# A change to a kernel

A Trainium2 kernel in raw Bass. Each change is traced through the code before it is run; then its result is given, and at the end why.

## The inputs

From the reference program:

~~~python
D_MODEL = 1024
BATCH = 1
SEQ = 512
DEPTH = 2
DEC_BATCH = 8
DEC_SEQ = 8
PAST_LEN = 256
PAGE_SIZE = 128
N_MIXERS = 2
N_A_LAYERS = (DEPTH + 1) // 2
N_B_LAYERS = DEPTH // 2
A_HEADS = 8
A_KDIM = 128
A_VDIM = 256
A_QK_WIDTH = A_HEADS * A_KDIM
A_V_WIDTH = A_HEADS * A_VDIM
A_CHUNK = 32
B_GROUPS = ((128, 1), (512, 4), (2048, 16))
B_HEADS_PER_GROUP = 4
B_HEAD_DIM = 128
B_N_HEADS = len(B_GROUPS) * B_HEADS_PER_GROUP
B_WIDTH = B_N_HEADS * B_HEAD_DIM
B_QBLOCK = 128
ROPE_THETA = 10000.0
EPS = 1e-6
kernel_name = 'hgrn2_dilated_swa_adaln_decode_step'
_drawn_inputs = setup_inputs
def setup_inputs(seed: int = 0) -> dict:
    key = jax.random.key(seed)
    ks = jax.random.split(key, 24)
    nrm = jax.random.normal
    f32 = jnp.float32
    Hg, hd = B_HEADS_PER_GROUP, B_HEAD_DIM
    return {
        'x_prompt': nrm(ks[0], (BATCH, SEQ, D_MODEL), f32),
        'x_sample': nrm(ks[1], (DEC_BATCH, DEC_SEQ, D_MODEL), f32),
        'state_hgrn': 0.5 * nrm(ks[2], (N_A_LAYERS, DEC_BATCH, A_HEADS, A_KDIM, A_VDIM), f32),
        'cache_kv_w128': nrm(ks[3], (N_B_LAYERS, DEC_BATCH, min(128, PAST_LEN), 2, Hg, hd), f32),
        'cache_kv_w512': nrm(ks[4], (N_B_LAYERS, DEC_BATCH, min(512, PAST_LEN), 2, Hg, hd), f32),
        'cache_kv_w2048': nrm(ks[5], (N_B_LAYERS, DEC_BATCH, min(2048, PAST_LEN), 2, Hg, hd), f32),
        'c_prompt': nrm(ks[6], (BATCH, D_MODEL), f32),
        'c_sample': nrm(ks[7], (DEC_BATCH, D_MODEL), f32),
        'norm_w': 1.0 + 0.01 * nrm(ks[8], (DEPTH, D_MODEL), f32),
        'ada_w': 0.5 * D_MODEL ** -0.5 * nrm(ks[9], (DEPTH, D_MODEL, 3 * D_MODEL), f32),
        'ada_b': 0.01 * nrm(ks[10], (DEPTH, 3 * D_MODEL), f32),
        'a_lower_bounds': 0.1 * nrm(ks[11], (DEPTH, A_QK_WIDTH), f32),
        'a_w_in': D_MODEL ** -0.5 * nrm(ks[12], (N_A_LAYERS, D_MODEL, 2 * A_QK_WIDTH + 2 * A_V_WIDTH), f32),
        'a_b_f': 0.1 * nrm(ks[13], (N_A_LAYERS, A_QK_WIDTH), f32),
        'a_g_norm_w': 1.0 + 0.01 * nrm(ks[14], (N_A_LAYERS, A_VDIM), f32),
        'a_w_out': A_V_WIDTH ** -0.5 * nrm(ks[15], (N_A_LAYERS, A_V_WIDTH, D_MODEL), f32),
        'b_w_in': D_MODEL ** -0.5 * nrm(ks[16], (N_B_LAYERS, D_MODEL, 4 * B_WIDTH), f32),
        'b_q_norm_w': 1.0 + 0.01 * nrm(ks[17], (N_B_LAYERS, B_HEAD_DIM), f32),
        'b_k_norm_w': 1.0 + 0.01 * nrm(ks[18], (N_B_LAYERS, B_HEAD_DIM), f32),
        'b_w_out': B_WIDTH ** -0.5 * nrm(ks[19], (N_B_LAYERS, B_WIDTH, D_MODEL), f32),
    }
def setup_inputs(seed=0):
    import zlib
    import numpy as np
    out = dict(_drawn_inputs(seed))
    spreads = {}
    factors = {'cache_kv_w128': 5.913,
     'cache_kv_w512': 8.0,
     'cache_kv_w2048': 8.0,
     'norm_w': 5.781,
     'a_g_norm_w': 8.0,
     'b_q_norm_w': 8.0,
     'b_k_norm_w': 8.0,
     'a_b_f': 3.167}
    for name, (base, spread) in spreads.items():
        noise = np.random.default_rng([zlib.crc32(name.encode()), seed]).standard_normal(out[name].shape)
        drawn = base * np.exp(spread * noise) if base else spread * noise
        out[name] = __import__('jax').numpy.asarray(drawn.astype(out[name].dtype))
    for name, factor in factors.items():
        out[name] = (out[name] * factor).astype(out[name].dtype)
    return out
~~~

## The kernel

This version passes the check below. Parts that the changes do not touch are left out, as marked.

~~~python
from contextlib import ExitStack
import numpy as np
import concourse.bass as bass
from concourse import mybir
F32 = mybir.dt.float32
F32R = mybir.dt.float32r
U8 = mybir.dt.uint8
ALU = mybir.AluOpType
ACT = mybir.ActivationFunctionType
AX_X = mybir.AxisListType.X
P = 128
D = 1024
KD = D // P
TP = 512
DB, DS = 8, 8
TS = DB * DS
T = TP + TS
HT = T // 2
# ... lines 19 to 23 left out
AH, ADK, ADV = 8, 128, 256
# ... lines 25 to 40 left out
KVS = 5
# ... lines 42 to 46 left out
def constants():
# ... lines 48 to 51 left out
    reset = np.ones((1, T), np.float32)
# ... lines 53 to 84 left out
    return out
def sample_keys(g):
    if g == 0:
        return PAST - 128 + np.arange(128)
    if g == 1:
        return np.arange(PAST)
    i, n = np.arange(P) // 16, np.arange(P) % 16
    return 16 * n + i
class Count:
    def __init__(self, eng, sem):
        self.eng, self.sem, self.n = eng, sem, 0
    def __call__(self, ins):
        self.n += 1
        ins.then_inc(self.sem, 1)
        self.eng.wait_ge(self.sem, self.n)
def program(nc, I, O):
    with ExitStack() as ctx:
        def sb(name, shape, dt=F32, stack=ctx):
            return stack.enter_context(nc.sbuf_tensor(name, shape, dt))
        def sem(name):
            return ctx.enter_context(nc.semaphore(name))
        raw = sb("raw", [P, RAWS, HALF])
        w_hi = sb("w_hi", [P, SPLITS, HALF], F32R)
        w_lo = sb("w_lo", [P, SPLITS, HALF], F32R)
        h_hi = sb("h_hi", [P, KD, T + TS], F32R)
        h_lo = sb("h_lo", [P, KD, T], F32R)
        h_flat = [h[:].rearrange("p k t -> p (k t)") for h in (h_hi, h_lo)]
        in_place = ExitStack()
        oz_low = sb("oz_low", [P, 2 * AH, T], F32R, stack=in_place)
# ... lines 114 to 120 stand in the diff
        NPAR = sum(n for _, n in PARAMS)
        params = sb("params", [P, NPAR])
        lb = sb("lb", [P, 2, AH])
        at_par = lambda i: params[:, sum(n for _, n in PARAMS[:i]):sum(n for _, n in PARAMS[:i + 1])]
        adab = at_par(0).rearrange("p (l m) -> p l m", l=2)
        normw = at_par(1).rearrange("p (l m) -> p l m", l=2)
        lbr = at_par(2).rearrange("p (l h) -> p l h", l=2)
        bf, gw = at_par(3), at_par(4)
        amp = sb("amp", [P, KD, NC_])
        xpark = nc.dram_tensor("xpark", (P, KD * T), F32, kind="Internal").ap()
        PJ = ctx.enter_context(nc.psum_tensor("PJ", [P, 4, 512], F32))
        X = ctx.enter_context(nc.psum_tensor("X", [P, 4, 512], F32))
        ada_banks = (X[:, 3, :], PJ[:, 3, :])
        ada_t0 = X[:, 3, 0:16 * NC_].rearrange("p (m n) -> p m n", n=NC_)
        WARM = 12
        FIRST_ADA = ((0, X[:, 2, :]), (2, PJ[:, 3, :]), (1, X[:, 2, :]), (3, X[:, 0, :]))
        s_const, s_x, s_c = sem("s_const"), [sem("s_x0"), sem("s_x1")], sem("s_c")
        s_ident, s_fold = sem("s_ident"), sem("s_fold")
        act_ch, dve_ch, pool_ch = sem("act_ch"), sem("dve_ch"), sem("pool_ch")
        raw_in = [sem(f"raw_in{i}") for i in range(RAWS)]
        raw_split = sem("raw_split")
        raw_used = sem("raw_used")
        hi_done = sem("hi_done")
        pj_ready = sem("pj_ready")
        pj_read = [sem("pj_read0"), sem("pj_read1")]
        ones_done, c_sig, c_silu, c_t, c_sb = (sem(x) for x in "ones_done c_sig c_silu c_t c_sb".split())
        x_t, x_sb = sem("x_t"), sem("x_sb")
        ada_done, amp_done = sem("ada_done"), sem("amp_done")
        adr_done, adt_done = sem("adr_done"), sem("adt_done")
        n_sq, n_ms, n_r, n_xr, n_lo = (sem(f"n_{x}") for x in "sq ms r xr lo".split())
        parked, unparked = sem("parked"), sem("unparked")
# ... lines 152 to 158 stand in the diff
        up_ready, up_read, os_ready, os_done = sem("up_ready"), sem("up_read"), sem("os_ready"), sem("os_done")
        ua_ready, ua_read, ub_read = sem("ua_ready"), sem("ua_read"), sem("ub_read")
        orow_ready, orow_done = sem("orow_ready"), sem("orow_done")
        op_ready, sq_done, ms_ready, ms_read, r_done, fin_done = (
            sem(x) for x in "op_ready sq_done ms_ready ms_read r_done fin_done".split())
        s0_in, s0_out, sp_out = [sem("s0_in0"), sem("s0_in1")], [sem("s0_out0"), sem("s0_out1")], sem("sp_out")
        lb_in, lb_exp = sem("lb_in"), sem("lb_exp")
        a_const, tab_done = sem("a_const"), sem("tab_done")
        a_rr, a_xn, a_cos, a_rot, rows_done = (sem(x) for x in "a_rr a_xn a_cos a_rot rows_done".split())
        k_out, v_out = [sem("k_out0"), sem("k_out1")], sem("v_out")
        qkt_ready, qkt_read = sem("qkt_ready"), sem("qkt_read")
        v0_t, v0_done = sem("v0_t"), sem("v0_done")
        za_sig = sem("za_sig")
        s_ready, s_mask, s_max, s_exp = sem("s_ready"), sem("s_mask"), sem("s_max"), sem("s_exp")
        c_in, w_exp, p_scaled = sem("c_in"), sem("w_exp"), sem("p_scaled")
        pt_ready, pt_read, o_ready, o_read = sem("pt_ready"), sem("pt_read"), sem("o_ready"), sem("o_read")
        kv_in = [sem(f"kv_in{i}") for i in range(KVS)]
        kc_t, kc_read, st_ready, qs_done = sem("kc_t"), sem("kc_read"), sem("st_ready"), sem("qs_done")
        prow_done, os_turned = sem("prow_done"), sem("os_turned")
        ss_ready, ss_mask, ss_max, ss_exp = sem("ss_ready"), sem("ss_mask"), sem("ss_max"), sem("ss_exp")
        cs_in, ws_exp, ps_scaled = sem("cs_in"), sem("ws_exp"), sem("ps_scaled")
        pts_ready, pts_read, os1_ready, os1_read, vc_used = (
            sem(x) for x in "pts_ready pts_read os1_ready os1_read vc_used".split())
        parked1, unparked1, y_t, y_read = (sem(x) for x in "parked1 unparked1 y_t y_read".split())
        y_out = [sem("y_out0"), sem("y_out1")]
        n_hx = sem("n_hx")
        par_in, par_t, par_done = sem("par_in"), sem("par_t"), sem("par_done")
        swap_in, swap_out, swap_read = sem("swap_in"), sem("swap_out"), sem("swap_read")
        low_out, seq_xn = sem("low_out"), sem("seq_xn")
# ... lines 188 to 274 left out
        def split_hi(key):
# ... lines 276 to 278 left out
            if i >= SPLITS:
# ... lines 280 to 282 left out
                elif old[0] == "out0" and old[2] == 0:
                    act.wait_ge(half_out, old[1] + 1)
# ... lines 285 to 289 left out
        def split_lo(key):
# ... lines 291 to 294 left out
            dve.tensor_tensor(w_lo[:, i % SPLITS, 0:size], raw[:, n % RAWS, 0:size],
                              w_hi[:, i % SPLITS, 0:size].bitcast(F32), ALU.subtract).then_inc(raw_split, 1)
# ... lines 297 to 302 left out
        def pj(t, n=HT):
# ... lines 304 to 306 left out
        def project_T(t, key, ks=range(KD), cut=HT):
# ... lines 308 to 345 left out
        def project_ada(n, bank):
# ... lines 347 to 349 left out
            for k in range(KD):
                q = k % 4 * 32
                last = nc.tensor.matmul(PJ[q:q + 32, bank, n % 4 * P:n % 4 * P + P], scT[:, k, :], w[:, k, :],
# ... lines 353 to 386 left out
                last.then_inc(pre_used, 1)
        def turn_late_ada(pe):
            pe.wait_ge(adr_done, 3 * KD // 2)
            for q in range(4):
                last = pe.transpose(X[:, 3, q * P:(q + 1) * P], late_adr[:, q * P:(q + 1) * P], ident[:])
            last.then_inc(adt_done, 1)
        def read_late_ada(chain):
            dve = nc.vector
            dve.wait_ge(adt_done, 3 * KD // 2)
            groups = X[:, 3, :].rearrange("p (m q n) -> p m n q", q=4, n=32)
            chain(dve.tensor_reduce(out=late_sum, in_=groups[:, :, 0:NC_, :], axis=AX_X, op=ALU.add))
            read_ada(1, 5 * 4, 6 * 4, late_sum)
        def read_ada(layer, m0, m1, src):
            nc.vector.tensor_tensor(ada[:, layer, m0:m1, :], src,
                                    adab[:, layer, m0:m1].unsqueeze(2).to_broadcast([P, m1 - m0, NC_]),
                                    ALU.add).then_inc(ada_done, 1)
        def read_ada_chunk(chain, c):
            nc.vector.wait_ge(adt_done, c + 1)
            groups = ada_banks[c // 11].rearrange("p (m q n) -> p m n q", q=4, n=32)
            chain(nc.vector.tensor_reduce(out=adsum[:], in_=groups[:, :, 0:NC_, :], axis=AX_X, op=ALU.add))
            read_ada(c // 6, c % 6 * 4, c % 6 * 4 + 4, adsum[:])
        def make_amp(layer, k0, k1):
            nc.vector.scalar_tensor_tensor(out=amp[:, k0:k1], in0=ada[:, layer, KD + k0:KD + k1, :], scalar=1.0,
                                           in1=normw[:, layer, k0:k1].unsqueeze(2).to_broadcast([P, k1 - k0, NC_]),
                                           op0=ALU.add, op1=ALU.mult).then_inc(amp_done, 1)
        def norm_pe(sq, slot):
            pe = nc.tensor
            if slot == 0:
                pe.wait_ge(sq_sum, 3 + KD - 2)
# ... lines 416 to 426 stand in the diff
        def norm_square(eng, xT, sq, k):
            if k >= 2:
                eng.wait_ge(sq_sum, 3 + k - 1)
            slot = min(k, 1)
            pairs = ((quarters(sq[:, slot, 0:TP]), perm(xT[:, k, 0:TP])), (sq[:, slot, TP:T], xT[:, k, TP:T]))
            for out, x in pairs:
                if eng is nc.scalar:
                    ins = eng.activation(out, x, ACT.Square)
                else:
                    ins = eng.tensor_tensor(out, x, x, ALU.mult)
            ins.then_inc(n_sq, 1)
        def add_square(sq, k):
            dve = nc.vector
            dve.wait_ge(n_sq, KD + k + 1)
            if k >= 2:
                dve.wait_ge(sq_sum, 3 + k - 1)
            dve.tensor_tensor(sq[:, 0, :], sq[:, 0, :], sq[:, 1, :], ALU.add).then_inc(sq_sum, 1)
        def second_norm_act(act, chain):
            def inverse_root(e, t0, t1):
                act.wait_ge(n_ms, 5 + 2 + e)
                chain(act.activation(rn1[:, t0:t1], X[:, e, 0:t1 - t0], ACT.Ln, bias=eps[:, 0:1], scale=1.0 / D))
                act.activation(rnp[:, t0:t1], rn1[:, t0:t1], ACT.Exp, scale=-0.5).then_inc(n_r, 1)
            for e, (t0, t1) in enumerate(FIRST_HALVES):
                inverse_root(e, t0, t1)
            for n, (k, t0, t1) in enumerate(NORM_PARTS):
                act.wait_ge(n_xr, KD + n + 1)
                act.activation(h_hi[:, k, t0:t1], xa[:, k, t0:t1], ACT.Identity, bias=ada[:, 1, k, 0:1]).then_inc(n_hx, 1)
                if n == 4:
                    inverse_root(2, TP, T)
# ... lines 456 to 469 left out
        def second_norm_dve(dve, chain):
# ... lines 471 to 473 left out
            def low(n):
                k, t0, t1 = NORM_PARTS[n]
                dve.wait_ge(n_hx, KD + n + 1)
                dve.scalar_tensor_tensor(out=h_lo[:, k, t0:t1], in0=xa[:, k, t0:t1], scalar=ada[:, 1, k, 0:1],
                                         in1=h_hi[:, k, t0:t1].bitcast(F32), op0=ALU.add, op1=ALU.subtract).then_inc(n_lo, 1)
            dve.wait_ge(n_xs, KD)
            for n in range(2):
                dve.wait_ge(n_r, 2 + n)
                scale_x(n)
            for n in range(2, KD + 1):
                dve.wait_ge(n_xr, KD + n - 1)
                low(n - 2)
                scale_x(n)
            dve.wait_ge(n_xr, 2 * KD + 1)
            low(KD - 1)
            dve.wait_ge(n_r, 4)
            chain(dve.tensor_tensor(xa[:, :, TP:T], xa[:, :, TP:T],
                                    rnp[:, TP:T].unsqueeze(1).to_broadcast([P, KD, TS]), ALU.mult))
            xs = xa[:, :, TP:T].rearrange("p k (b t) -> p k b t", b=DB)
            dve.tensor_tensor(xs, xs, ada[:, 1, 0:KD, 1:].unsqueeze(3).to_broadcast([P, KD, DB, DS]),
                              ALU.add).then_inc(n_hs, 1)
            low(KD)
            dve.wait_ge(n_hx, 2 * KD + 2)
            for low_seqs in (h_lo[:, :, TP:T], h_hi[:, :, T:T + TS]):
                ins = dve.tensor_tensor(low_seqs, xa[:, :, TP:T], h_hi[:, :, TP:T].bitcast(F32), ALU.subtract)
            ins.then_inc(n_lo, 1)
        def x_turned(k):
            return PJ[:, 2 * (k % 2), :], PJ[:, 2 * (k % 2) + 1, 0:TS]
        def first_norm_pe(n):
            pe = nc.tensor
            if n < 3:
                pe.wait_ge(sq_sum, n + 1)
            else:
# ... lines 507 to 513 stand in the diff
            for k in range(KD):
                if k == KD // 2:
                    pe.wait_ge(s_x[1], 16)
                if k >= 2:
                    pe.wait_ge(x_sb, k - 1)
                rows, seqs = x_turned(k)
                for t in range(CH):
                    pe.transpose(rows[:, t * P:(t + 1) * P], x_row[:, t, k * P:(k + 1) * P], ident[:])
                pe.transpose(seqs, x_row[0:TS, CH, k * P:(k + 1) * P], ident[0:TS, 0:TS]).then_inc(x_t, 1)
                if k == 3:
                    pe.wait_ge(par_in, 16 * len(PARAMS))
                    pe.transpose(X[:, 2, 0:NPAR], par_rows, ident[0:NPAR, 0:NPAR]).then_inc(par_t, 1)
                if k == 4:
                    pe.wait_ge(ones_done, 3)
                    first_norm_pe(0)
                if k == 6:
                    first_norm_pe(1)
                if k == 5:
                    pe.wait_ge(c_sb, 1)
                    pe.wait_ge(par_done, 1)
                    first_ada(0)
            first_norm_pe(2)
            first_norm_pe(3)
            first_norm_pe(4)
            pe.wait_ge(s_fold, 16)
            pe.wait_ge(x_sb, KD)
            first_ada(1)
# ... lines 541 to 547 stand in the diff
                    first_ada(2)
                if k == 1:
                    pe.wait_ge(n_r, 1)
                    first_ada(3)
                    turn_ada(adr0[:, 1], 2, ada_t0[:, 4:8])
                    turn_ada(adr0[:, 3], 3, ada_t0[:, 12:16])
        def first_tickets(pe, k):
            pe.wait_ge(n_hx, k + 1)
            pe.wait_ge(n_lo, k + 1)
            for t in range(2):
                pe.wait_ge(raw_split, t + 1)
                wh, wl = parts_of(("w", 0, t))
                for i, (a, b) in enumerate(((wh, h_hi), (wh, h_lo), (wl, h_hi))):
                    for e in range(2):
                        last = pe.matmul(PJ[:, 2 * t + e, 0:HT], a[:, k, :], b[:, k, e * HT:(e + 1) * HT],
                                         start=(k == 0 and i == 0), stop=(k == KD - 1 and i == 2))
                if k == KD - 1:
                    last.then_inc(pj_ready, 1)
        def first_act(act, chain):
            act.wait_ge(ones_done, 2)
            logs_and_exps()
            for k in range(KD):
                if k == 6:
                    split_hi(("w", 0, 0))
                act.wait_ge(x_sb, k + 1)
                if k >= 4:
                    act.wait_ge(n_ms, (k - 2) // 2)
                act.activation(nsq[:, k % 4, :], xT[:, k, :], ACT.Square).then_inc(n_sq, 1)
            act.wait_ge(n_ms, 5)
            chain(act.activation(halves(rn[:]), X[:, 0:2, 0:HT], ACT.Ln, bias=eps[:, 0:1], scale=1.0 / D))
# ... lines 578 to 592 left out
        def first_dve(dve, chain):
            def scale_x(k):
                dve.tensor_tensor(oz[:, k, 0:TP], xT[:, k, 0:TP], rn[:, 0:TP], ALU.mult).then_inc(n_xr, 1)
            def low(k):
                dve.wait_ge(n_hx, k + 1)
                dve.tensor_tensor(h_hi[:, k, T:T + TS], oz[:, k, TP:T], h_hi[:, k, TP:T].bitcast(F32), ALU.subtract)
                dve.tensor_tensor(h_lo[:, k, :], oz[:, k, :], h_hi[:, k, 0:T].bitcast(F32), ALU.subtract).then_inc(n_lo, 1)
# ... lines 600 to 625 left out
            chain(dve.tensor_tensor(lbr, lbr, lb[:, 0].unsqueeze(1).to_broadcast([P, 2, AH]), ALU.subtract))
# ... lines 627 to 660 left out
        xT = sb("xT0", [P, KD, T], stack=pro)
        nsq = sb("nsq", [P, 4, T], stack=pro)
        rn = sb("rn", [P, T], stack=pro)
        oz_flat = oz[:].rearrange("p a b -> p (a b)")
        x_row = oz_flat[:, 0:5 * D].rearrange("p (t f) -> p t f", t=5)
        c_row, c_sg = oz_flat[0:NC_, 5 * D:6 * D], oz_flat[0:NC_, 6 * D:7 * D]
        adr0 = oz_flat[:, 7 * D:9 * D].rearrange("p (c n) -> p c n", c=4)
        par_rows = oz_flat[0:NPAR, 7 * D:7 * D + P]
        pro.close()
        st = ExitStack()
        lev = sb("lev", [P, MASKED, BL], U8, stack=st)
        eye = sb("eye", [P, BL], stack=st)
        reset = sb("reset", [P, T], stack=st)
        seqm = sb("seqm", [P, 2], stack=st)
        q_ = sb("q_", [P, 2, T], stack=st)
        k_ = sb("k_", [P, 2, T], stack=st)
        b_ = sb("b_", [P, T], stack=st)
        qe = sb("qe", [P, 2, T], stack=st)
        fg = sb("fg", [P, T], stack=st)
        dl = sb("dl", [P, 2, CH + DB], stack=st)
        v_ = sb("v_", [P, 2, CH + 1, ADV], stack=st)
        s0 = sb("s0", [P, 2, DB, ADV], stack=st)
        sc = sb("sc", [P, CH, ADV], stack=st)
        kz = sb("kz", [P, 2, ADK], stack=st)
        kr = sb("kr", [P, CH, ADK], stack=st)
        at = sb("at", [P, CH, P], stack=st)
        atd = sb("atd", [P, NB, BL], stack=st)
        atz = sb("atz", [P, 2, BL], stack=st)
        qk = sb("qk", [P, len(LEVELS), T], stack=st)
        dd = sb("dd", [P, 2, T], stack=st)
        kh = sb("kh", [P, T + TS], stack=st)
        sq0 = sb("sq0", [P, 2, T], stack=st)
        os_ = sb("os_", [P, 2, TS], stack=st)
        v_low = sb("v_low", [TS, ADV], stack=st)
        qz = sb("qz", [P, 2, DB, 32], stack=st)
        orow = sb("orow", [P, ADV], stack=st)
        twice = sb("twice", [P, TS], stack=st)
        adr = sb("adr", [P, 512], stack=st)
# ... lines 699 to 704 stand in the diff
        xT1 = sb("xT1", [P, KD, T], stack=st1)
        nsq1 = sb("nsq1", [P, 2, T], stack=st1)
        rn1 = sb("rn1", [P, T], stack=st1)
        rnp = sb("rnp", [P, T], stack=st1)
        yg = sb("yg", [P, 2, TS], stack=st1)
        st1.close()
        def blocks(ap, L):
            n = T if L <= 4 else TP
            return ap[:, 0:n].rearrange("p (n s l) -> p n s l", s=2, l=L)
        def pool_scan(pool, h):
            b = h % 2
            pool.wait_ge(dl_done, h + 1)
            wait_read(pool, ticket_w(h, 0))
            seqs = lambda ap: ap[:, TP:T].rearrange("p (n t) -> p n t", t=DS)
            nc.gpsimd.tensor_tensor(qz[:, b, :, 0:DS], seqs(qe[:, b]), seqs(q_[:, b]), ALU.mult).then_inc(qe_done, 1)
            nc.gpsimd.tensor_tensor(qe[:, b, 0:TP], qe[:, b, 0:TP], q_[:, b, 0:TP], ALU.mult).then_inc(qe_done, 1)
        def dve_level(dve, h, i):
            b, x = h % 2, XS * h + i
            dve.wait_ge(exp_done, x + 1)
            if i < 7:
                if h >= 1:
                    dve.wait_ge(gram_ready, 3 * (h - 1) + (i + 1) // 3 + 1)
                e, o = blocks(dd[:, x % 2], LEVELS[i]), blocks(qk[:, i], LEVELS[i])
                dve.tensor_tensor(o[:, :, 0], blocks(k_[:, b], LEVELS[i])[:, :, 0], e[:, :, 0], ALU.mult)
                dve.tensor_tensor(o[:, :, 1], blocks(q_[:, b], LEVELS[i])[:, :, 1], e[:, :, 1], ALU.mult).then_inc(lv_done, 1)
            else:
                if h >= 1:
                    dve.wait_ge(kt_ready, h)
                seqs = lambda ap: ap[:, TP:T].unsqueeze(1).to_broadcast([P, 2, TS])
# ... lines 734 to 736 left out
        def act_step(act, chain, h):
# ... lines 738 to 763 left out
            if end:
# ... lines 765 to 767 left out
                act.activation(sq0[:, 0, 0:TP], X[:, 0, :], ACT.Ln, bias=eps[:, 0:1], scale=1.0 / ADV)
                act.activation(sq0[:, 0, TP:T], X[:, 1, 0:TS], ACT.Ln, bias=eps[:, 0:1], scale=1.0 / ADV).then_inc(ms_read, 1)
                act.wait_ge(ms_read, f + 1)
                act.activation(sq0[:, 0, :], sq0[:, 0, :], ACT.Exp, scale=-0.5).then_inc(r_done, 1)
            if h > AH:
                split_hi(("out0", 1, 1))
            if h == AH:
# ... lines 775 to 780 left out
                ins.then_inc(at_done, 1)
# ... lines 782 to 798 left out
            if scan:
# ... lines 800 to 803 left out
                if h == AH:
                    act.wait_ge(up_ready, g + 1)
                    act.wait_ge(sp_out, 16 * g)
                    act.activation(sc[:, 0], X[:, 0, 0:ADV], ACT.Copy).then_inc(at_done, 1)
# ... lines 808 to 832 left out
            if h == AH:
# ... lines 834 to 837 left out
                ins.then_inc(at_done, 1)
            if scan:
# ... lines 840 to 844 left out
                chain(act.activation(sq0[:, :, 0:TP], X[:, 2:4, :], ACT.Square))
                act.activation(sq0[:, :, TP:T], os_[:], ACT.Square).then_inc(sq_done, 1)
# ... lines 847 to 877 left out
        def dve_sub(dve, h, i):
# ... lines 879 to 882 left out
            if i < 7:
# ... lines 884 to 886 left out
                dve.tensor_tensor(o[:, :, 0], last, bb[:, :, 0], ALU.subtract)
                dve.tensor_tensor(o[:, :, 1], bb[:, :, 1], last, ALU.subtract).then_inc(sub_done, 1)
            else:
                for ap, o, n in ((b_[:, 0:TP], d[:, 0:TP], P), (b_[:, TP:T], d[:, TP:T], DS)):
                    bb, oo = (y.rearrange("p (c t) -> p c t", t=n) for y in (ap, o))
                    ins = dve.tensor_tensor(oo, bb[:, :, n - 1:n].to_broadcast([P, bb.shape[1], n]), bb, ALU.subtract)
                ins.then_inc(sub_done, 1)
        def dve_step(dve, chain, h):
# ... lines 895 to 916 left out
            if end:
                dve.wait_ge(r_done, f + 1)
                for j in range(2):
                    dve.scalar_tensor_tensor(out=sq0[:, 1, 0:TP], in0=X[:, 2 + j, :], scalar=gw[:, j:j + 1],
                                             in1=sq0[:, 0, 0:TP], op0=ALU.mult, op1=ALU.mult)
                    chain(dve.scalar_tensor_tensor(out=sq0[:, 1, TP:T], in0=os_[:, j], scalar=gw[:, j:j + 1],
                                                   in1=sq0[:, 0, TP:T], op0=ALU.mult, op1=ALU.mult))
                    dve.tensor_tensor(oz[:, 2 * f + j], oz[:, 2 * f + j], sq0[:, 1], ALU.mult).then_inc(fin_done, 1)
# ... lines 925 to 939 left out
            def masked_keys():
                dve.wait_ge(kt_ready, g + 1)
                bank, c0 = seq_keys_at(g)
                kz_in = [P, 2, ADK]
                dve.tensor_tensor(kz[:], X[:, bank, c0:c0 + P].unsqueeze(1).to_broadcast(kz_in),
# ... lines 945 to 969 left out
            if scan:
# ... lines 971 to 975 left out
                else:
                    dve.wait_ge(at_done, 2)
# ... lines 978 to 1065 left out
        def pe_turn_seq_keys(pe, g):
            bank, c0 = seq_keys_at(g)
            if g < AH - 1:
                pe.wait_ge(gram_read, 3 * g + 2)
            else:
                pe.wait_ge(at_done, 1)
            pe.transpose(X[:, bank, c0:c0 + P], kh[:, TP:T + TS], ident[:]).then_inc(kt_ready, 1)
# ... lines 1073 to 1086 left out
                    n = q % 2 * 4 + q // 2 * 2 + i
                    last = pe.matmul(X[32 * q:32 * q + 32, 2, 0:ADV], own(qz[:, b], n), s0[:, b, n],
                                     start=(i == 0 and q >= 2), stop=(i == 1))
            last.then_inc(orow_ready, 1)
        def pe_chunk_states(pe, g):
            wait_read(pe, ticket_w(g, 2))
            pe.wait_ge(kr_done, g + 1)
            if g < AH - 1:
                pe.wait_ge(kz_done, g + 1)
            for c in range(CH):
                if c % 2 == 0:
                    pe.wait_ge(gram_read, 3 * g + 1 + c // 2)
                last = pe.matmul(X[:, c // 2, c % 2 * ADV:(c % 2 + 1) * ADV], kr[:, c], v_[:, g % 2, c], start=True, stop=True)
            last.then_inc(up_ready, 1)
        def pe_seq_out(pe, g):
            pe.wait_ge(orow_done, g + 1)
            if g == 0:
                pe.wait_ge(ones_done, 5)
            for j in range(2):
                last = pe.matmul(X[:, 2, 384 + j * TS:384 + (j + 1) * TS], orow[:, j * P:(j + 1) * P], twice[:],
                                 start=True, stop=True)
            last.then_inc(os_ready, 1)
        def pe_new_states(pe, g):
            for m in range(2):
                for r in range(4):
                    rows = slice(32 * r, 32 * r + 32)
                    last = pe.matmul(X[:, r, m * ADV:(m + 1) * ADV], kz[rows, m], v_[rows, g % 2, CH],
                                     start=True, stop=True)
            last.then_inc(ua_ready, 1)
# ... lines 1116 to 1128 stand in the diff
            new, scan, end = h < AH, 0 <= g < AH, 0 <= f
            if new and h:
                project_T(ticket_w(h, 0), ("w", h, 0))
            if end and new:
                pe_mean(pe, f)
            if h == AH:
                out0_units(2)
                pe_mean(pe, f)
                out0_units(3)
                pe_grams(pe, g, 0)
                out0_units(4)
                pe_grams(pe, g, 1)
                pe_grams(pe, g, 2)
                out0_units(5)
                pe_turn_keys(pe, g)
                out0_units(6)
                pe_chunk_states(pe, g)
                pe_seq_rows(pe, g)
                out0_units(7)
                pe_seq_out(pe, g)
                out0_units(8)
            if h > AH:
                out0_units(11)
                pe_mean(pe, f)
                out0_units(14)
                pe.wait_ge(ada_done, 3 + AH)
                pe_out(pe, "out0", 1, range(8))
            if new and h:
                project_T(ticket_w(h, 1), ("w", h, 1))
# ... lines 1158 to 1202 left out
            if scan:
                pe.wait_ge(ua_read, g + 1)
                if h == AH:
                    pe.wait_ge(at_done, 3)
# ... lines 1207 to 1214 left out
        def pe_out(pe, name, m, blocks):
            layer, nk = (0, 8) if name == "out0" else (1, 6)
            t = (OUT0, OUT1)[layer] + m
            for n in blocks:
# ... lines 1219 to 1226 left out
                lo = oz_low[:, blk, :]
# ... lines 1228 to 1231 left out
                if layer == 0 and n == nk - 1:
                    last.then_inc(half_out, 1)
# ... lines 1234 to 1243 left out
        def oz_lo(n0, n1):
            for n in range(n0, n1):
                nc.vector.wait_ge(oh_done, n + 1)
                nc.vector.tensor_tensor(oz_low[:, n, :], oz[:, n, :], o_hi(n).bitcast(F32),
                                        ALU.subtract).then_inc(ol_done, 1)
# ... lines 1249 to 1336 left out
        def kv_load(sp, j, i):
# ... lines 1338 to 1344 left out
            slot = m % KVS
            src = I[CACHES[n]][0, :, :, side, j, :].rearrange("b k c -> k b c")
            if n == 3:
                parts = [(kvc[16 * x:16 * x + 16, slot], src[x:PAST:16]) for x in range(DS)]
            else:
                k0 = P * (n == 2)
                parts = [(kvc[:, slot], src[k0:k0 + P])]
            for dst, ap in parts:
                sp.dma_start(dst, ap).then_inc(kv_in[slot], 16)
# ... lines 1354 to 1376 left out
        after = {}
# ... lines 1378 to 1393 left out
        def chunk_in(j, g, c):
            t0, n, p, bank = chunk(c)
# ... lines 1396 to 1399 left out
            else:
                out = PJ[:, bank, :].rearrange("p (t f) -> p t f", t=2)
# ... lines 1402 to 1404 left out
        def rope_act(act, chain, j, g, c):
            t0, n, p, bank = chunk(c)
# ... lines 1407 to 1428 left out
        def rope_dve(dve, chain, j, g, c):
            t0, n, p, bank = chunk(c)
# ... lines 1431 to 1452 left out
        def rope_pool(pool, j, g, c):
            t0, n, p, bank = chunk(c)
# ... lines 1455 to 1612 left out
        def pe_swap(pe, n, bank):
# ... lines 1614 to 1619 left out
            pe.matmul(X[:, bank, 384:384 + w], (to_rows, to_nat)[n % 2], swap_z[:, 0:w],
# ... lines 1621 to 1688 left out
        def pe_attention(pe, j):
            a, old = j - 1, j > 0
            for k in range(12 if j < GH - 1 else 8):
# ... lines 1692 to 1702 left out
                else:
                    project_T(ticket_a(j, k), ("a", j, k), cut=HP if k == 8 else HT)
# ... lines 1705 to 1938 left out
        def dve_attention(dve, chain, j):
# ... lines 1940 to 1976 left out
            def weigh(n, nmx, w, low, n_max, maxes, done):
# ... lines 1978 to 1980 left out
                dve.tensor_tensor(w, low.unsqueeze(1).to_broadcast([n, 3, low.shape[1]]), nmx, ALU.subtract).then_inc(done, 1)
# ... lines 1982 to 2051 left out
            def o1_lo(n0, n1):
                for n in range(n0, n1):
                    dve.wait_ge(oh_done, 2 * AH + n + 1)
                    blk = n % 3 * GH + n // 3
                    dve.tensor_tensor(oz_low[:, blk, :], oz[:, blk, :], o_hi(n).bitcast(F32),
                                      ALU.subtract).then_inc(ol_done, 1)
# ... lines 2058 to 2156 left out
        def pe_y(pe, m):
# ... lines 2158 to 2160 left out
            bank = 2 * (m % 2)
            for t in range(CH):
                pe.transpose(X[:, bank, t * P:(t + 1) * P], xT2[:, m, t * P:(t + 1) * P], ident[:])
            pe.transpose(X[:, bank + 1, 0:P], xT2[:, m, T - P:T], ident[:]).then_inc(y_t, 1)
        def act_y(act, m):
            act.wait_ge(y_t, m + 1)
            bank = 2 * (m % 2)
            if m >= 2:
                act.wait_ge(y_out[m % 2], 32 * (m // 2))
            act.activation(yr[:, m % 2, 0:CH, :], X[:, bank, :].rearrange("p (t f) -> p t f", t=CH), ACT.Copy)
            act.activation(yr[TS:P, m % 2, CH, :], X[TS:P, bank + 1, 0:P], ACT.Copy).then_inc(y_read, 1)
# ... lines 2172 to 2180 left out
        def _(sp):
# ... lines 2182 to 2217 left out
                if key == ("out0", 1, 1):
                    sp.wait_ge(fin_done, 2 * AH)
                    sp.wait_ge(sp_out, 16 * AH)
                    sp.wait_ge(s0_out[0], 16 * AH // 2)
                    sp.wait_ge(s0_out[1], 16 * AH // 2)
                    sp.dma_start(xT1[:].rearrange("p k t -> p (k t)"), xpark).then_inc(unparked, 16)
                if key == ("out0", 2, 1):
                    load_attention_constants(sp)
                if key[0] == "out0" and key[1] in (3, 4):
                    i = 2 * (key[1] - 3) + key[2]
                    sp.dma_start(late_w[i], cols(adaw[1], 0, KD, (20 + i) * P, P)).then_inc(pre_in[0], 16)
                if key[0] == "w" and key[2] == 5:
                    h = key[1]
                    if h >= 2:
                        sp.wait_ge(s0_out[h % 2], 16 * (h // 2))
                    sp.dma_start(s0[:, h % 2], I["state_hgrn"][0, :, h].rearrange("b k v -> k b v")).then_inc(s0_in[h % 2], 16)
                if key == ("a", 0, 2):
                    wait_read(sp, OUT0 + 6)
                    wait_read(sp, OUT0 + 7)
                    sp.dma_start(xpark1, xT1[:].rearrange("p k t -> p (k t)")).then_inc(parked1, 16)
                for what, args in after.get(n, ()):
                    what(sp, *args)
                if key == ("out1", 1, 1):
                    sp.wait_ge(os1_read, GH)
                    sp.wait_ge(k_out[0], 80 * 6)
                    sp.wait_ge(k_out[1], 80 * 6)
                    sp.wait_ge(v_out, 192 * GH)
                    sp.dma_start(xT2[:].rearrange("p k t -> p (k t)"), xpark1).then_inc(unparked1, 16)
            for x in range(2):
# ... lines 2247 to 2253 stand in the diff
                s = n % 2 * 2
                pool.wait_ge(n_sq, 2 * n + 2)
                nc.gpsimd.tensor_tensor(nsq[:, s], nsq[:, s], nsq[:, s + 1], ALU.add).then_inc(sq_sum, 1)
            pool.wait_ge(n_ms, 5)
            nc.gpsimd.memset(qz[:], 0.0).then_inc(ones_done, 1)
            pool.wait_ge(ones_done, 4)
            pool.wait_ge(parked, 16)
            nc.gpsimd.tensor_tensor(twice[:], ident[:, 0:TS], ident[:, TS:P], ALU.add).then_inc(ones_done, 1)
            for h in range(AH + 1):
                if h < AH:
                    pool_scan(pool, h)
# ... lines 2265 to 2270 stand in the diff
            nc.gpsimd.memset(qs, 0.0).then_inc(zeros_done, 1)
            pool.wait_ge(pre_used, 5)
            nc.gpsimd.memset(pz[:], 0.0).then_inc(zeros_done, 1)
            pool.wait_ge(zeros_done, 1)
            pool.wait_ge(tab_done, 1)
            for j in range(GH):
                for g in range(3):
                    for c in range(3):
                        rope_pool(pool, j, g, c)
                for g in range(3):
                    pool.wait_ge(qkt_read, 3 * j + g + 1)
                    if j or g:
                        pool.wait_ge(st_ready, 4 * j + (0, 1, 3)[g])
                    nc.gpsimd.tensor_copy(qs[:, :, 0:DS], qkT[:, g, 0, TP:T].rearrange("p (b t) -> p b t", b=DB)).then_inc(qs_done, 1)
        @block.scalar
        def _(act):
            chain = Count(act, act_ch)
            act.dma_start(c_row[0:1, :], I["c_prompt"]).then_inc(s_c, 16)
            act.dma_start(c_row[1:NC_, :], I["c_sample"]).then_inc(s_c, 16)
            act.wait_ge(s_c, 32)
            act.activation(c_sg[:], c_row[:], ACT.Sigmoid).then_inc(c_sig, 1)
            row = 0
            for name, n in PARAMS:
                act.dma_start(par_rows[row:row + n, :], I[name].rearrange("l (m p) -> (l m) p", p=P)).then_inc(par_in, 16)
                row += n
            act.dma_start(fold[:], I["c_fold"]).then_inc(s_fold, 16)
            first_act(act, chain)
            split_hi(("w", 0, 2))
            for h in range(AH + 2):
# ... lines 2300 to 2319 left out
        def _(dve):
# ... lines 2321 to 2324 left out
            dve.wait_ge(ones_done, 3)
# ... lines 2326 to 2338 left out
            for m in range(KD):
                split_out(split_lo, "out0", m)
                if m == 0:
                    split_lo(("out0", 1, 1))
                    dve.wait_ge(unparked, 16)
                    dve.tensor_copy(late_scT, scT[:])
                if m == KD - 1:
                    split_lo(("a", 0, 0))
                    split_lo(("a", 0, 1))
                if m == 4:
                    attention_tables(dve, chain)
                dve_residual(dve, chain, 0, OUT0 + m, m, xT1, yg)
                if m == KD - 1:
                    wait_read(dve, OUT0 + m)
                    norm_square(dve, xT1, nsq1, m)
                    split_lo(("a", 0, 2))
                amplify(m)
                if 1 <= m < KD - 1:
                    add_square(nsq1, m)
            second_norm_dve(dve, chain)
            dve.wait_ge(tab_done, 1)
            dve.wait_ge(parked1, 16)
            dve.memset(rows[TS:P, :, CH], 0.0)
            for j in range(GH):
                dve_attention(dve, chain, j)
            dve.wait_ge(unparked1, 16)
            for m in range(KD):
                split_out(split_lo, "out1", m)
                dve_residual(dve, chain, 1, OUT1 + m, m, xT2, yg2)
        @block.tensor
# ... lines 2369 to 2382 stand in the diff
            out0_units(16)
            for m in range(1, KD):
                pe_out(pe, "out0", m, range(8 if m == 1 else 0, 16))
            norm_pe(nsq1, 0)
            late_ada(range(0, 2))
            norm_pe(nsq1, 1)
            late_ada(range(2, 4))
            for j in range(GH):
                pe_attention(pe, j)
            pe_last(pe)
            for m in range(KD):
                pe_out(pe, "out1", m, range(BH))
                if m:
                    pe_y(pe, m - 1)
            pe_y(pe, KD - 1)
INPUTS = ("x_prompt", "x_sample", "state_hgrn", "cache_kv_w128", "cache_kv_w512", "cache_kv_w2048", "c_prompt",
          "c_sample", "norm_w", "ada_w", "ada_b", "a_lower_bounds", "a_w_in", "a_b_f", "a_g_norm_w", "a_w_out",
          "b_w_in", "b_q_norm_w", "b_k_norm_w", "b_w_out")
OUTPUTS = (("y_prompt", (1, TP, D)), ("y_sample", (DB, DS, D)),
           ("hgrn_prompt", (1, 1, AH, ADK, ADV)), ("hgrn_sample", (1, DB, AH, ADK, ADV)),
           ("kv128_prompt", (1, 1, 128, 2, GH, BHD)), ("kv128_sample", (1, DB, DS, 2, GH, BHD)),
           ("kv512_prompt", (1, 1, TP, 2, GH, BHD)), ("kv512_sample", (1, DB, DS, 2, GH, BHD)),
           ("kv2048_prompt", (1, 1, TP, 2, GH, BHD)), ("kv2048_sample", (1, DB, DS, 2, GH, BHD)))
def kernel(**inputs):
    import concourse.bacc as bacc
    from concourse.bass_utils import run_bass_kernel_spmd
    nc = bacc.Bacc("TRN2", target_bir_lowering=False, num_devices=1)
    arrays, I, O = {}, {}, {}
    given = {name: np.ascontiguousarray(inputs[name]) for name in INPUTS}
# ... lines 2412 to 2420 left out
~~~

## The check

Each version is built for the chip and then run in the instruction-level simulator with its race detector on. The run must end, and the outputs must be finite and agree with the reference within bounds. A version can fail by a data race, a semaphore race, a deadlock, NaN or inf, wrong values, a read of memory that it has not written, or a refusal by the build. The simulator fills memory that was never written with NaN and refuses most reads of bytes that still belong to an earlier tile.

## Change 1, to the kernel above

~~~diff
--- before.py
+++ after.py
@@ -114,7 +114,8 @@
         in_place.close()
         oz = sb("oz", [P, 2 * AH, T])
         ident = sb("ident", [P, P])
-        ones = sb("ones", [P, P])
+        ones_r = sb("ones_r", [P, P], F32R)
+        ones = ones_r[:].bitcast(F32)
         eps = sb("eps", [P, 1])
         ada = sb("ada", [P, 2, 3 * KD, NC_])
         PARAMS = (("ada_b", 2 * 3 * KD), ("norm_w", 2 * KD), ("a_lower_bounds", 2 * AH), ("a_b_f", AH), ("a_g_norm_w", 2))
@@ -152,7 +153,7 @@
         q_sig, z_sig, k_done, g_done, b_done, eb_done, dl_done, qe_done = (
             sem(x) for x in "q_sig z_sig k_done g_done b_done eb_done dl_done qe_done".split())
         sum_done, vs_done = sem("sum_done"), sem("vs_done")
-        at_done, half_out = sem("at_done"), sem("half_out")
+        at_done, half_out, ones_in = sem("at_done"), sem("half_out"), sem("ones_in")
         sub_done, exp_done, lv_done = sem("sub_done"), sem("exp_done"), sem("lv_done")
         gram_ready, gram_read = sem("gram_ready"), sem("gram_read")
         kt_ready, kr_done, kz_done = sem("kt_ready"), sem("kr_done"), sem("kz_done")
@@ -416,11 +417,11 @@
             else:
                 pe.wait_ge(n_sq, 2 * KD)
             for e in range(2):
-                last = pe.matmul(X[:, e, 0:TP // 2], ones[:], sq[:, slot, e * TP // 2:(e + 1) * TP // 2],
+                last = pe.matmul(X[:, e, 0:TP // 2], ones, sq[:, slot, e * TP // 2:(e + 1) * TP // 2],
                                  start=(slot == 0), stop=(slot == 1))
                 if slot:
                     last.then_inc(n_ms, 1)
-            last = pe.matmul(X[:, 2, 0:TS], ones[:], sq[:, slot, TP:T], start=(slot == 0), stop=(slot == 1))
+            last = pe.matmul(X[:, 2, 0:TS], ones, sq[:, slot, TP:T], start=(slot == 0), stop=(slot == 1))
             last.then_inc(n_ms, 1)
         def logs_and_exps():
             nc.scalar.preload_act_table_set("natural_log_exp_and_others")
@@ -507,7 +508,7 @@
                 pe.wait_ge(n_sq, n + 4)
             slot = (0, 2, 0, 2, 3)[n]
             for e in range(2):
-                last = pe.matmul(X[:, e, 0:HT], ones[:], nsq[:, slot, e * HT:(e + 1) * HT], start=(n == 0), stop=(n == 4))
+                last = pe.matmul(X[:, e, 0:HT], ones, nsq[:, slot, e * HT:(e + 1) * HT], start=(n == 0), stop=(n == 4))
             last.then_inc(n_ms, 1)
         def first_pe(pe):
             pe.wait_ge(s_x[0], 32)
@@ -541,7 +542,7 @@
             turn_ada(adr0[:, 0], 0, ada_t0[:, 0:4])
             turn_ada(adr0[:, 2], 1, ada_t0[:, 8:12])
             for _ in range(12):
-                pe.matmul(X[:, 2, 0:P], ones[:], ones[:], start=True, stop=True)
+                pe.matmul(X[:, 2, 0:P], ones, ones, start=True, stop=True)
             for k in range(KD):
                 first_tickets(pe, k)
                 if k == 0:
@@ -699,6 +700,7 @@
         adsum = sb("adsum", [P, 4, NC_], stack=st)
         st.close()
         cond.close()
+        sum_hi, sum_lo = (oz_low[:, 2 * AH - 2 + x, :] for x in range(2))
         lev_raw = oz_flat[:, 5 * D:5 * D + (MASKED + 1) * BL]
         st1 = ExitStack()
         sb("tables", [P, 2 * (CH + 1) * 2 * BHD], stack=st1)
@@ -1116,13 +1118,17 @@
         def pe_mean(pe, f):
             halved = f < AH - 2
             if halved:
-                pe.wait_ge(sum_done, f + 1)
+                pe.wait_ge(sum_done, 3 * f + 3)
             else:
                 pe.wait_ge(sq_done, f + 1)
             pe.wait_ge(ub_read, f + 1)
             for bank, a, z in ((0, 0, TP), (1, TP, T)):
-                for j in range(1 if halved else 2):
-                    last = pe.matmul(X[:, bank, 0:z - a], ones[:], sq0[:, j, a:z], start=(j == 0), stop=(halved or j == 1))
+                for j in range(2):
+                    if halved:
+                        one, x = ones_r[:], (sum_hi, sum_lo)[j]
+                    else:
+                        one, x = ones, sq0[:, j]
+                    last = pe.matmul(X[:, bank, 0:z - a], one, x[:, a:z], start=(j == 0), stop=(j == 1))
             last.then_inc(ms_ready, 1)
         def pe_step(pe, h):
             b, g, f = h % 2, h - 1, h - 2
@@ -2247,7 +2253,9 @@
                 sp.wait_ge(y_out[x], 32 * (KD // 2))
         @block.gpsimd
         def _(pool):
-            nc.gpsimd.memset(ones[:], 1.0).then_inc(ones_done, 1)
+            nc.gpsimd.memset(ones, 1.0).then_inc(ones_in, 1)
+            pool.wait_ge(ones_in, 1)
+            nc.gpsimd.tensor_copy(ones_r[:], ones).then_inc(ones_done, 1)
             nc.gpsimd.memset(eps[:], EPS).then_inc(ones_done, 1)
             nc.gpsimd.memset(scT[:], 0.0).then_inc(ones_done, 1)
             for n in range(3):
@@ -2265,6 +2273,10 @@
                 if 1 <= h <= AH - 2:
                     pool.wait_ge(sq_done, h)
                     nc.gpsimd.tensor_tensor(sq0[:, 0], sq0[:, 0], sq0[:, 1], ALU.add).then_inc(sum_done, 1)
+                    pool.wait_ge(sum_done, 3 * h - 2)
+                    nc.gpsimd.tensor_copy(sum_hi, sq0[:, 0]).then_inc(sum_done, 1)
+                    pool.wait_ge(sum_done, 3 * h - 1)
+                    nc.gpsimd.tensor_tensor(sum_lo, sq0[:, 0], sum_hi.bitcast(F32), ALU.subtract).then_inc(sum_done, 1)
             pool.wait_ge(n_lo, 2 * KD + 2)
             pool.wait_ge(n_hx, 2 * KD + 2)
             pool.wait_ge(parked1, 16)
@@ -2369,14 +2381,14 @@
         def _(pe):
             pe.wait_ge(ones_done, 1)
             for _ in range(WARM):
-                pe.matmul(X[:, 0, 0:P], ones[:], ones[:], start=True, stop=True)
+                pe.matmul(X[:, 0, 0:P], ones, ones, start=True, stop=True)
             pe.wait_ge(c_silu, 1)
             pe.wait_ge(s_ident, 16)
             for k in range(KD):
                 last = pe.transpose(X[:, 3, k * NC_:(k + 1) * NC_], c_sg[:, k * P:(k + 1) * P], ident[0:NC_, 0:NC_])
             last.then_inc(c_t, 1)
             for _ in range(6):
-                pe.matmul(X[:, 0, 0:P], ones[:], ones[:], start=True, stop=True)
+                pe.matmul(X[:, 0, 0:P], ones, ones, start=True, stop=True)
             first_pe(pe)
             for h in range(AH + 2):
                 pe_step(pe, h)
~~~

### Trace

1. Hunks, in the diff's order.
- `ones` becomes `ones_r` [128,128] F32R, with `ones` an F32 bitcast view of the same bytes.
- A new semaphore `ones_in` is added.
- `norm_pe`, `first_norm_pe`, the filler matmuls and the warm-up matmuls write `ones` in place of `ones[:]`.
- `sum_hi, sum_lo` name `oz_low[:, 14, :]` and `oz_low[:, 15, :]`, each [128,576] F32R.
- `pe_mean` waits for `sum_done >= 3*f+3`. In the halved case it issues two F32R matmuls per bank on X banks 0 and 1, over `sum_hi` and then `sum_lo`.
- Pool start: a memset to the F32 view increments `ones_in`, then after a wait an in-place copy into `ones_r` increments `ones_done`.
- Pool loop: for h = 1..6 a copy to `sum_hi` and a subtract to `sum_lo` are added, each incrementing `sum_done`.

2. `ones`. `nc.gpsimd.memset(ones, 1.0).then_inc(ones_in, 1)`, then `pool.wait_ge(ones_in, 1)`, then the copy. The wait orders the copy after the memset on Pool. `ones_done` still receives the copy as 1, eps as 2 and scT as 3, in queue order. The Trainium skill's GPSIMD page says each core starts N+1 only after its own share of N, so eps cannot complete ahead of the copy. `pe.wait_ge(ones_done, 1)` therefore sees finished ones, and the later thresholds 2, 3, 4 and 5 keep their meaning. The buffer size is unchanged at 512 bytes per partition. 1.0 is exact after rounding, so the F32 matmuls are unaffected.

3. Operand legality. Could the F32R matmul mix types? The stationary operand is `ones_r[:]` (F32R) and the moving one is `sum_hi` or `sum_lo` (F32R), so they agree. The moving widths are 512 and 64, each inside one bank of 512 fp32. The last writer of `ones_r` is an F32R-output copy. The writers of the two sums are an F32R-output copy and an F32R-output subtract, so each operand comes from a rounding instruction. Pool touches only SBUF here. One residue: the memset writes the same bytes through an F32 view, and whether the builder objects to that is not shown.

4. Accumulation. For bank 0, j=0 has `start=True, stop=False` and j=1 has `start=False, stop=True`; then bank 1 does the same on columns 0:64. The groups are opened one after another in different banks, so no `first_mm` clears another open group. In the unhalved branch `x = sq0[:, j]`, and `x[:, a:z]` equals the old slice. The sum is split into a rounded high part and the remainder, and ones times each gives back the fp32 sum to about the split's precision.

5. Counts of `sum_done`. At h=1 the add makes 1, `wait 3*1-2 = 1`, the copy makes 2, `wait 2`, the subtract makes 3. `pe_mean(0)` waits for 3. At h=3 the counts are 7, 8, 9, with waits 7 and 8, and f=2 waits for 9. At h=6 they are 16, 17, 18, with waits 16 and 17, and f=5 waits for 18. f=6 and f=7 are not halved and wait for `sq_done` 7 and 8. Every count is reached, and all the increments come from one queue with a wait between them. No other printed line waits on `sum_done`.

6. Where do `sum_hi` and `sum_lo` lie? `oz_low` is allocated on `in_place`, which closes just before `oz` with the same shape and element size, so block n of one is block n of the other; `oz_lo` already writes `oz_low[:, n]` from `oz[:, n]`. The sums thus occupy `oz_flat` columns 8064..9215, which are `oz` blocks 14 and 15 of head 7. Three other users need checking.

7. The prologue. `adr0 = oz_flat[:, 7*D:9*D]` covers 7168..9215 and so overlaps both sums. Does anything still read it at h=1? Its printed readers are the `turn_ada` transposes in `first_pe`, the last of them inside `first_tickets` at k=1, all before `pe_step(0)`. Pool writes only after `sq_done >= 1`, which ACT signals after reading X results of head 0 that PE made later. TensorE matmuls complete in program order per the skill, so the reads are finished. `x_row` (0..5119), `c_row` and `c_sg` (5120..7167) and `scale_x` in blocks 0..7 lie below 8064. `lev_raw` starts at 5120 and would need 2944 columns to reach; its constants are left out, but it is a prologue load too.

8. Head 7's gate. `oz[:, 2*f+j]` at f=7 is read as an operand, so something earlier fills blocks 14 and 15 with z. Could that happen before `pe_mean(5)` reads the sums? The last sum is written at Pool h=6 and read in `pe_step(7)`, where `project_T(ticket_w(7, 0))` comes first, then `pe_mean(5)`, then ticket 1 and the rest. Ticket 0 feeds `q_`, since `pool_scan` waits for its read before using `q_`. The z projection of head 7 is a later ticket, so its PSUM result follows the mean's matmuls on PE, and any engine that writes z to `oz` waits for that result. Heads 0..6 write blocks 0..13 only. The exact z-writing lines are left out; the PE order closes the case.

9. Reuse between heads. At h the copy overwrites `sum_hi` while `pe_mean(h-2)` may still read it? Pool first waits for `sq_done >= h`, which ACT signals late in its step h. Earlier in that step ACT takes the Ln of X banks 0 and 1, the result of `pe_mean(h-2)`. That read needs `ms_ready`, incremented by the last matmul, so the mean's reads are over. The wait line itself is in the omitted 765-767.

10. `sq0`. ACT's Ln overwrites `sq0[:, 0]` while Pool may still read it for the subtract? ACT needs `ms_ready`, PE needs `sum_done` 3f+3, and that is the subtract's own increment. DVE writes `sq0[:, 1]` only after `r_done`, later still. Closed.

11. Pool read-after-write. The copy reads the add's output after wait 3h-2, and the subtract reads `sum_hi` after wait 3h-1; both cover all 576 columns, and the PE slices 0:512 and 512:576 were written by Pool. No unwritten byte is read.

12. Deadlock. The new Pool instructions depend only on `sq_done` h and on Pool itself. `pool_scan(h+1)` comes later but gates nothing that produces `sq_done` h. `pe_mean(f)` at step f+2 waits for Pool work of h = f+1, whose `pool_scan(h)` belongs to the preceding step. There is no cycle.

13. The end. `oz_lo` writes blocks 14 and 15 only when head 7 has finished, long after f=5 in step 7; neither sum is used from h=8.

14. The riskiest access is the writing of the two sums over `oz` blocks 14 and 15. It is closed by PE order in step 7, `pe_mean` before the later tickets, and by `sq_done` against `adr0`. What remains open is an unseen user of those blocks and the builder's view of the F32 memset under an F32R operand. No failing access was found, so the forecast is a pass.

Verdict before the run: it passes the check (chance of passing: 80 in 100).

### Result

The version passed the check. It also gave the right result on a Trainium2 chip.

## Why change 1 passed

A near version was refused by the build:

~~~text
AssertionError: memset: ap has dtype dt.float32r, which MEMSET cannot write (the compiler back end fails NEFF generation with NCC_IXCG864, an ISA check); memset a float32 bitcast of the access pattern instead, ap.bitcast(dt.float32), which fills it with the constant's float32 bits (a float32r matmul truncates the low 12 mantissa bits of whatever the tile holds)
  line 2429, in kernel: program(nc, I, O)
  line 2255, in program: @block.gpsimd
  line 2257, in _: nc.gpsimd.memset(ones_r[:], 1.0).then_inc(ones_done, 1)
~~~

From that version to this one (the hunks that bear on the fault; 3 others are left out):

~~~diff
--- before.py
+++ after.py
@@ -154,5 +154,5 @@
             sem(x) for x in "q_sig z_sig k_done g_done b_done eb_done dl_done qe_done".split())
         sum_done, vs_done = sem("sum_done"), sem("vs_done")
-        at_done, half_out = sem("at_done"), sem("half_out")
+        at_done, half_out, ones_in = sem("at_done"), sem("half_out"), sem("ones_in")
         sub_done, exp_done, lv_done = sem("sub_done"), sem("exp_done"), sem("lv_done")
         gram_ready, gram_read = sem("gram_ready"), sem("gram_read")
@@ -703,4 +701,5 @@
         st.close()
         cond.close()
+        sum_hi, sum_lo = (oz_low[:, 2 * AH - 2 + x, :] for x in range(2))
         lev_raw = oz_flat[:, 5 * D:5 * D + (MASKED + 1) * BL]
         st1 = ExitStack()
@@ -2255,5 +2254,7 @@
         @block.gpsimd
         def _(pool):
-            nc.gpsimd.memset(ones_r[:], 1.0).then_inc(ones_done, 1)
+            nc.gpsimd.memset(ones, 1.0).then_inc(ones_in, 1)
+            pool.wait_ge(ones_in, 1)
+            nc.gpsimd.tensor_copy(ones_r[:], ones).then_inc(ones_done, 1)
             nc.gpsimd.memset(eps[:], EPS).then_inc(ones_done, 1)
             nc.gpsimd.memset(scT[:], 0.0).then_inc(ones_done, 1)
~~~

The place most easily broken is the fill of `ones_r`, now F32R. The near version wrote `nc.gpsimd.memset(ones_r[:], 1.0)`, and the build refused it. The message names that line and states the rule: MEMSET cannot write float32r, and a float32 bitcast is to be filled instead.

This version fills `ones`, which is `ones_r[:].bitcast(F32)`. Then `pool.wait_ge(ones_in, 1)` holds the copy `tensor_copy(ones_r[:], ones)` until the fill has completed, and the copy carries the `ones_done` increment. `ones_done` therefore still reaches 1 only with finished ones. 1.0 has a zero mantissa, so the truncation of the low 12 bits that the message describes loses nothing.

The printed hunks also add the line that puts `sum_hi` and `sum_lo` in `oz_low` blocks 14 and 15; where the near version kept them is not printed. Its build stopped at the memset, so it shows nothing about that placement (not run).

The new placement overlaps `adr0`. PE reads that for the last printed time before `pe_step(0)`, and Pool's first write waits for `sq_done` 1. `pe_mean` waits for `3 * f + 3`, the subtract's increment. The lines that fill `oz` with z are left out, so that side rests on the clean run and the right result on the chip.

The trace in hindsight. Steps 2 and 3 decided it: the fill goes through the F32 view and a waited copy writes the F32R name. Step 3 left "whether the builder objects to that" open; the result settles that it does not, and the near message recommends that form.

Step 7 is false in "the last of them inside `first_tickets` at k=1": those `turn_ada` calls stand in the loop of `first_pe`, after `first_tickets(pe, k)` returns. Its conclusion stands.

The counts recompute: 3, 9 and 18 for f = 0, 2 and 5, and columns 8064 to 9215.

Step 8 (which ticket carries z), step 9 (the `ms_ready` wait), step 12 (what `pool_scan` gates) and step 13 rested on left-out lines; the clean run met no fault there.

To carry over. When a constant tile becomes F32R, check that its memset writes a float32 bitcast, that any instruction that then writes the F32R name is ordered after the memset by a wait or an explicit drain, and that its readers' wait covers that instruction, not the memset alone.
